# A change to a kernel

A Trainium2 kernel in Tile for eight cores. Each change is traced through the code before it is run; then its result is given, and at the end why.

## The inputs

From the reference program:

~~~python
D_MODEL = 1024
BATCH = 1
SEQ = 512
DEPTH = 1
N_Q_HEADS = 16
N_KV_HEADS = 2
HEAD_DIM = 64
Q_GROUP = N_Q_HEADS // N_KV_HEADS
WINDOW = 128
BLOCK = 128
ATTN_W = N_Q_HEADS * HEAD_DIM
KV_W = N_KV_HEADS * HEAD_DIM
N_BUCKETS = 32
MAX_DISTANCE = 128
LRU_W = D_MODEL
LRU_BLOCKS = 8
LRU_BW = LRU_W // LRU_BLOCKS
CONV_W = 4
LRU_C = 8.0
N_EXPERTS = 16
N_GROUPS = 4
EXPERTS_PER_GROUP = N_EXPERTS // N_GROUPS
TOP_K = 2
EXPERT_FF = 512
ALPHA = (2 * DEPTH) ** 0.25
BETA = (8 * DEPTH) ** -0.25
LN_EPS = 1e-5
IN_SPLITS = (ATTN_W, KV_W, KV_W, LRU_W, LRU_W, D_MODEL, D_MODEL)
IN_W = sum(IN_SPLITS)
kernel_name = "hybrid_swa_rglru_grouped_moe_deepnorm_adaln"
~~~

The reference program's inputs, by name, type and shape, before any split over the cores:

~~~text
x: bfloat16 [1, 512, 1024]
c: bfloat16 [1, 1024]
ada_w: bfloat16 [1, 1024, 6144]
ada_b: bfloat16 [1, 6144]
w_in: bfloat16 [1, 1024, 5376]
attn_sink: bfloat16 [1, 16]
rel_bias: bfloat16 [32, 16]
conv_w: bfloat16 [1, 4, 1024]
conv_b: bfloat16 [1, 1024]
lru_wa: bfloat16 [1, 8, 128, 128]
lru_ba: bfloat16 [1, 1024]
lru_wx: bfloat16 [1, 8, 128, 128]
lru_bx: bfloat16 [1, 1024]
lru_lambda: bfloat16 [1, 1024]
w_out: bfloat16 [1, 1024, 1024]
ln1_g: bfloat16 [1, 1024]
ln1_b: bfloat16 [1, 1024]
router_w: bfloat16 [1024, 16]
router_b: bfloat16 [16]
moe_w_gate: bfloat16 [1, 16, 1024, 512]
moe_w_up: bfloat16 [1, 16, 1024, 512]
moe_w_down: bfloat16 [1, 16, 512, 1024]
ln2_g: bfloat16 [1, 1024]
ln2_b: bfloat16 [1, 1024]
~~~

## The kernel

This version passes the check below.

~~~python
import contextlib
import math
import numpy as np
import ml_dtypes
from concourse import bass, mybir
from concourse.libnrt import ArmIdentity, fabric_of
F32 = mybir.dt.float32
BF = mybir.dt.bfloat16
I32 = mybir.dt.int32
ALU = mybir.AluOpType
AF = mybir.ActivationFunctionType
AX = mybir.AxisListType
ET = mybir.EngineType
ALL = ("core_a", "core_b", "hbm")
GRP = [list(range(8))]
ALPHA = 2.0 ** 0.25
EPS = 1e-5
NB = 32
def input_shard_spec():
    return {
        "c": (None, ALL),
        "ada_w": (None, ALL, None),
        "attn_sink": (None, ALL),
        "rel_bias": (None, ALL),
        "conv_w": (None, None, ALL),
        "conv_b": (None, ALL),
        "lru_wa": (None, ALL, None, None),
        "lru_ba": (None, ALL),
        "lru_wx": (None, ALL, None, None),
        "lru_bx": (None, ALL),
        "lru_lambda": (None, ALL),
        "ln2_g": (None, ALL),
        "ln2_b": (None, ALL),
        "moe_w_gate": (None, "core_a", None, "hbm"),
        "moe_w_up": (None, "core_a", None, "hbm"),
        "moe_w_down": (None, "core_a", "hbm", None),
    }
def _bucket(dist):
    me = NB // 2
    d = np.maximum(dist, 0)
    df = np.maximum(d, 1).astype(np.float32)
    large = me + (np.log(df / me) / math.log(128 / me) * (NB - me)).astype(np.int32)
    large = np.minimum(large, NB - 1)
    return np.where(d < me, d, large).astype(np.int32)
def _consts():
    p = np.arange(128)
    ident = np.eye(128).astype(ml_dtypes.bfloat16)
    anti = ident[::-1]
    tri = (p[:, None] < p[None, :]).astype(ml_dtypes.bfloat16)
    base = np.tile((np.array([0, 511, 512, 1023]) - 256) * np.array([1, -1, 1, -1]), (128, 4))
    sign = np.tile(np.array([1, -1, 1, -1]), (128, 4))
    first = np.tile(np.array([3, 2, 1, 0], dtype=np.int32), (128, 4)).view(np.float32)
    j = np.arange(8)
    pcol = p[:, None] + 128 * j[None, :] - np.where(j < 4, 256, 767)[None, :]
    cf = np.concatenate([base, sign, first, pcol], 1).astype(np.float32)
    oh = np.zeros((128, 128))
    dist = 127 - p
    oh[_bucket(dist), p] = 1
    cb = np.concatenate([anti, tri, cf.view(ml_dtypes.bfloat16)], 1)
    ident = np.concatenate([ident, oh.astype(ml_dtypes.bfloat16)], 1)
    return np.ascontiguousarray(ident), np.ascontiguousarray(cb)
def kernel(tc, ins, outs):
    nc = tc.nc
    V, S, G, T = nc.vector, nc.scalar, nc.gpsimd, nc.tensor
    id_np, cb_np = _consts()
    d_id = nc.inline_tensor(id_np, name="c_id")
    d_cb = nc.inline_tensor(cb_np, name="c_all")
    with contextlib.ExitStack() as st:
        sb = st.enter_context(tc.sbuf_pool(name="sb", bufs=1))
        pm = st.enter_context(tc.psum_pool(name="pm", bufs=4))
        pd = st.enter_context(tc.psum_pool(name="pd", bufs=4))
        dr = st.enter_context(tc.tile_pool(name="dr", bufs=1, space=bass.MemoryType.DRAM))
        st.enter_context(tc.manual_schedule(engines={ET.PE, ET.Activation, ET.DVE, ET.Pool, ET.SP}))
        cnt = [0]
        shared = {"snd2": "snd", "R2": "uT", "oall": "Y", "PT": "adaw", "X": "xs", "ax1": "tr", "z2": "ti",
                  "zg": "th", "zc": "w2"}
        def t(shape, dt=F32, name=None):
            return sb.tile(shape, dt, name=name, tag=shared.get(name, name))
        def pmt(shape=(128, 512), dt=F32):
            cnt[0] += 1
            return pm.tile(list(shape), dt, name=f"pm{cnt[0]}", tag="pm")
        def pdt(shape=(128, 512), dt=F32):
            cnt[0] += 1
            return pd.tile(list(shape), dt, name=f"pd{cnt[0]}", tag="pd")
        def sync_dep(later, earlier):
            tc.add_manual_dep(later.ins, earlier.ins.name,
                              mybir.DependencyInfo(mybir.DependencyClass.Sync, mybir.DependencyReason.DATA), reason="load pacing")
        ident_oh = t([128, 256], BF, "ident")
        ident, oh32 = ident_oh[:, 0:128], ident_oh[0:32, 128:256]
        ccol = t([128, 1], BF, "ccol")
        lamc = t([128, 1], BF, "lamc")
        prow = t([48, 128], BF, "prow")
        prow2 = t([23, 128], BF, "prow2")
        adaw = t([128, 6144], BF, "adaw")
        xs = t([128, 4, 1024], BF, "xs")
        wa = t([128, 128], BF, "wa")
        wx = t([128, 128], BF, "wx")
        rel = t([32, 2], BF, "rel")
        sinkb = t([128, 2], BF, "sinkb")
        cb = t([128, 368], BF, "cb")
        rwb = t([128, 8, 16], BF, "rwb")
        rbb = t([128, 16], BF, "rbb")
        lnr = t([128, 4, 128], BF, "lnr")
        cact = t([128, 4], F32, "cact")
        zerow = t([128, 512], BF, "zerow")
        maa = t([128, 8, 16], F32, "maa")
        V.memset(cact[:], 0.0)
        S.activation(cact[:, 3:4], cact[:, 3:4], AF.Tanh)
        for a in range(2):
            nc.sync.dma_start(out=adaw[:, 1024 * a:1024 * a + 1024], in_=ins["ada_w"][0, :, 1024 * a:1024 * a + 1024])
        S.dma_start(out=ccol[:], in_=ins["c"][:, :].rearrange("o p -> p o"))
        S.dma_start(out=prow[0:48, :], in_=ins["ada_b"][:, :].rearrange("o (r p) -> (o r) p", p=128))
        S.dma_start(out=ident_oh[:], in_=d_id[:, :])
        V.memset(zerow[:], 0.0)
        first = contextlib.ExitStack()
        cc1 = first.enter_context(tc.collective(replica_groups=GRP, shared_outs=[maa[:]], sems=1))
        nc.sync.dma_start(out=lamc[:], in_=ins["lru_lambda"][:, :].rearrange("o p -> p o"))
        pieces = (range(0, 2), range(2, 3), range(3, 4))
        def xload(r):
            return nc.sync.dma_start(out=xs[:, r[0]:r[-1] + 1, :], in_=ins["x"][0, 128 * r[0]:128 * r[-1] + 128, :].rearrange("(a p) f -> p a f", p=128))
        xload(pieces[0])
        xload(pieces[1])
        nc.sync.dma_start(out=prow2[22:23, :], in_=ins["lru_bx"][:, :])
        pid = nc.sync.partition_id()
        quad = pid // 4
        G.dma_start(out=rel[:], in_=ins["rel_bias"][:, :])
        G.dma_start(out=prow2[16:20, :], in_=ins["conv_w"][0, :, :])
        G.dma_start(out=prow2[20:21, :], in_=ins["conv_b"][:, :])
        G.dma_start(out=prow2[21:22, :], in_=ins["lru_ba"][:, :])
        anti = cb[:, 0:128]
        tri = cb[:, 128:256]
        cf = cb[:, 256:368].bitcast(F32)
        base4 = cf[:, 0:16]
        sign4 = cf[:, 16:32]
        first4 = cb[:, 256:368].bitcast(I32)[:, 32:48]
        pcol = cf[:, 48:56]
        onesb = t([128, 128], BF, "onesb")
        qz = t([128, 2, 512], BF, "qz")
        vz = t([128, 4, 2, 128], BF, "vz")
        lxp = t([128, 515], BF, "lxp")
        erow = t([2, 384], BF, "erow")
        onesf = t([128, 128], F32, "onesf")
        V.memset(erow[:], -1e30)
        V.memset(onesb[:], 1.0)
        V.memset(onesf[:], 1.0)
        V.memset(lxp[:, 0:3], 0.0)
        warm0 = pmt()
        def heat(n, dst):
            for i in range(n):
                T.matmul(dst[:], zerow[:, 0:128], zerow[:], start=True, stop=True)
        pidT = T.partition_id()
        heat(5, warm0)
        V.memset(vz[:], 0.0)
        V.memset(qz[64:128, :, :], 0.0)
        S.activation(cact[:, 0:1], ccol[:], AF.Tanh, scale=0.5)
        V.tensor_scalar(cact[:, 1:2], cact[:, 0:1], 0.5, 0.5, ALU.mult, ALU.add)
        V.tensor_tensor(cact[:, 2:3], cact[:, 1:2], ccol[:], ALU.mult)
        chl = t([128, 2], BF, "chl")
        V.tensor_copy(chl[:, 0:1], cact[:, 2:3])
        V.tensor_tensor(chl[:, 1:2], cact[:, 2:3], chl[:, 0:1], ALU.subtract)
        mod = t([128, 48], F32, "mod")
        def mod_part(lo, hi, nm):
            n = hi - lo
            ps = pmt([128, n, 2])
            for j in range(n):
                mm = T.matmul(ps[:, j, :], adaw[:, 128 * (lo + j):128 * (lo + j + 1)], chl[:], start=True, stop=True)
            part = t([128, n], F32, "mp" + nm)
            return part, V.tensor_reduce(part[:], ps[:, :, :], AX.X, ALU.add), mm
        px = [pdt([128, 2, 512], BF) for _ in range(4)]
        def xtrans(h):
            for k in range(8):
                for a in pieces[h]:
                    T.transpose(px[k // 2][:, k % 2, 128 * a:128 * a + 128], xs[:, a, 128 * k:128 * k + 128], ident)
        part1, red1, mm1 = mod_part(0, 16, "a")
        sp = t([128, 4], F32, "sp")
        V.tensor_scalar(sp[:, 0:1], lamc[:], -1.0, 0.0, ALU.mult, ALU.max)
        V.scalar_tensor_tensor(sp[:, 1:2], lamc[:], 0.0, sp[:, 0:1], ALU.max, ALU.add)
        S.activation(sp[:, 2:3], sp[:, 1:2], AF.Exp, scale=-1.0)
        S.activation(sp[:, 2:3], sp[:, 2:3], AF.Ln, bias=1.0)
        S.activation(cact[:, 3:4], cact[:, 3:4], AF.Tanh)
        inc1 = cc1.remote_dma_broadcast_einops(maa[:], part1[:], remote_sem=cc1.sems[0], repeat="R p f -> S p R f")
        cc1.wait_inc(cc1.sems[0], inc1, acquire=[maa[:]])
        first.close()
        ma2 = t([128, 8, 32], F32, "mab")
        second = contextlib.ExitStack()
        cc2 = second.enter_context(tc.collective(replica_groups=GRP, shared_outs=[ma2[:]], sems=1))
        heat(3, warm0)
        pp = pmt([128, 48], BF)
        T.transpose(pp[:, :], prow[:, :], ident[0:48, 0:48])
        adab = t([128, 48], F32, "adab")
        V.tensor_copy(adab[:], pp[:, :])
        pe_ = pmt([2, 128])
        T.matmul(pe_[:, :], rel[:], oh32, start=True, stop=True)
        V.tensor_copy(erow[:, 128:256], pe_[:, :])
        e_d = dr.tile([2, 384], BF, name="e_d")
        G.dma_start(out=e_d[:, :], in_=erow[:])
        xtrans(0)
        win = ins["w_in"]
        def wload(name, off, width=128, w=None):
            w = t([128, 8, width], BF, name) if w is None else w
            i = nc.sync.dma_start(out=w[:, :, :], in_=win[0, :, bass.ds(off, width)].rearrange("(k p) f -> p k f", p=128))
            return w, i
        sync_dep(xload(pieces[2]), mm1)
        w_lx = [t([128, 4, 128], BF, f"w_lx{h}") for h in range(2)]
        for h in range(2):
            i_x = nc.sync.dma_start(out=w_lx[h][:], in_=win[0, 512 * h:512 * h + 512, bass.ds(pid * 128 + 1280, 128)].rearrange("(k p) f -> p k f", p=128))
            sync_dep(i_x, red1)
        nc.sync.dma_start(out=prow2[0:8, :], in_=ins["ln1_g"][:, :].rearrange("o (r p) -> (o r) p", p=128))
        nc.sync.dma_start(out=prow2[8:16, :], in_=ins["ln1_b"][:, :].rearrange("o (r p) -> (o r) p", p=128))
        w_q, _ = wload("w_q", pid * 128)
        w_kv = t([128, 8, 128], BF, "w_kv")
        wload("", 1024 + quad * 64, 64, w_kv[:, :, 0:64])
        wload("", 1152 + quad * 64, 64, w_kv[:, :, 64:128])
        w_lg, _ = wload("w_lg", 2304 + pid * 128)
        Bt = t([128, 2, 256], BF, "Bt")
        row = e_d[0:1, 0:256]
        nc.sync.dma_start(out=Bt[:], in_=bass.AP(row.tensor, row.offset, [[1, 128], [384, 2], [1, 256]]))
        nc.sync.dma_start(out=adaw[:, 2048:6144], in_=ins["ada_w"][0, :, 2048:6144])
        w_gb, _ = wload("w_gb", 4352 + pid * 128)
        w_ga, _ = wload("w_ga", 3328 + pid * 128)
        wor = t([128, 1024], BF, "worr")
        nc.sync.dma_start(out=wor[:], in_=ins["w_out"][0, bass.ds(pid * 128, 128), :])
        half = (pid // 2) % 2
        wg = t([128, 4, 8, 256], BF, "wg")
        wu = t([128, 4, 8, 256], BF, "wu")
        wd = t([128, 4, 2, 1024], BF, "wd")
        todo = [(w, g, i) for i in range(2) for w in "gud" for g in (1, 0)]
        heavy = []
        def load_experts(n, after=None):
            for m in range(n):
                w, g, i = todo.pop(0)
                e = bass.ds(half * 2 + (4 * g + i), 1)
                if w == "d":
                    d = nc.sync.dma_start(out=wd[:, 2 * g + i], in_=ins["moe_w_down"][0, e, :, :].rearrange("o (f p) d -> p (o f) d", p=128))
                else:
                    dst, nm = (wg, "moe_w_gate") if w == "g" else (wu, "moe_w_up")
                    d = nc.sync.dma_start(out=dst[:, 2 * g + i], in_=ins[nm][0, e, :, :].rearrange("o (k p) f -> p (o k) f", p=128))
                if len(heavy) >= 3:
                    sync_dep(d, heavy[-3])
                if after is not None and m < 3:
                    sync_dep(d, after)
                heavy.append(d)
        G.dma_start(out=cb[:], in_=d_cb[:, :])
        G.dma_start(out=sinkb[:], in_=ins["attn_sink"][0, :].partition_broadcast(128))
        G.dma_start(out=wa[:], in_=ins["lru_wa"][0, 0, :, :])
        G.dma_start(out=wx[:], in_=ins["lru_wx"][0, 0, :, :])
        pidG = G.partition_id()
        G.dma_start(out=rwb[:], in_=ins["router_w"][:, :].rearrange("(r p) e -> p r e", p=128))
        G.dma_start(out=rbb[:], in_=ins["router_b"][:].partition_broadcast(128))
        iota = t([128, 512], BF, "iota")
        G.iota(iota[:], pattern=[[1, 512]], base=-256, channel_multiplier=0, allow_small_or_imprecise_dtypes=True)
        axn = t([128, 4, 128], F32, "axn")
        G.tensor_scalar(axn[:], xs[:, :, bass.ds(pidG * 128, 128)], ALPHA, 0.0, ALU.mult, ALU.add)
        xtrans(1)
        xtrans(2)
        V.tensor_reduce(mod[:, 0:16], maa[:].rearrange("p r f -> p f r"), AX.X, ALU.add)
        V.tensor_tensor(mod[:, 0:16], mod[:, 0:16], adab[:, 0:16], ALU.add)
        sc1 = t([128, 8], F32, "sc1")
        V.tensor_scalar(sc1[:], mod[:, 8:16], 1.0, None, ALU.add)
        uT = t([128, 8, 512], BF, "uT")
        for k in range(8):
            src = px[k // 2][:, k % 2, :]
            if k in (2, 3, 6):
                S.activation(uT[:, k, :], src, AF.Identity, bias=mod[:, k:k + 1], scale=sc1[:, k:k + 1])
            else:
                V.tensor_scalar(uT[:, k, :], src, sc1[:, k:k + 1], mod[:, k:k + 1], ALU.mult, ALU.add)
        def proj(w):
            ps = pdt()
            for k in range(8):
                T.matmul(ps[:, :], w[:, k, :], uT[:, k, :], start=(k == 0), stop=(k == 7))
            return ps
        p_lx = pdt()
        for k in range(8):
            T.matmul(p_lx[:, :], w_lx[k // 4][:, k % 4, :], uT[:, k, :], start=(k == 0), stop=(k == 7))
        S.copy(lxp[:, 3:515], p_lx[:, :])
        pp2 = pmt([128, 23], BF)
        T.transpose(pp2[:, :], prow2[:, :], ident[0:23, 0:23])
        pc = t([128, 23], F32, "pc")
        V.tensor_copy(pc[:], pp2[:, :])
        cvw, cvb, ln1g, ln1b = pc[:, 16:20], pc[:, 20:21], pc[:, 0:8], pc[:, 8:16]
        hba = t([128, 2], F32, "hba")
        V.tensor_scalar(hba[:], pc[:, 21:23], 0.5, None, ALU.mult)
        xcf = t([128, 512], F32, "xcf")
        xc = t([128, 512], BF, "xc")
        V.tensor_scalar(xcf[:], lxp[:, 0:512], cvw[:, 0:1], cvb, ALU.mult, ALU.add)
        for j in range(1, 4):
            V.scalar_tensor_tensor(xc[:] if j == 3 else xcf[:], lxp[:, j:j + 512], cvw[:, j:j + 1], xcf[:], ALU.mult, ALU.add)
        p_q = proj(w_q)
        S.mul(qz[0:64, 0, :], p_q[0:64, :], 0.125)
        S.mul(qz[0:64, 1, :], p_q[64:128, :], 0.125)
        identf = t([128, 128], F32, "identf")
        S.copy(identf[:], ident)
        V.tensor_tensor(sp[:, 3:4], sp[:, 0:1], sp[:, 2:3], ALU.add)
        k2 = t([128, 1], F32, "k2")
        V.tensor_scalar(k2[:], sp[:, 3:4], -4.0, None, ALU.mult)
        nk2 = t([128, 1], F32, "nk2")
        V.tensor_scalar(nk2[:], sp[:, 3:4], 2.0, None, ALU.mult)
        V.tensor_copy(Bt[:, :, 0], sinkb[:])
        p_kv = pdt()
        p_ri = [pdt(), pdt()]
        for k in range(8):
            T.matmul(p_kv[:, :], w_kv[:, k, :], uT[:, k, :], start=(k == 0), stop=(k == 7))
            if k in (4, 5):
                T.matmul(p_ri[k - 4][:, :], (wa, wx)[k - 4][:], xc[:], start=True, stop=True)
        tr = t([128, 512], F32, "tr")
        S.activation(tr[:], p_ri[0][:, :], AF.Tanh, bias=hba[:, 0:1], scale=0.5)
        th = t([128, 512], F32, "th")
        S.activation(th[:], tr[:], AF.Tanh, bias=nk2[:], scale=nk2[:])
        ti = t([128, 512], F32, "ti")
        S.activation(ti[:], p_ri[1][:, :], AF.Tanh, bias=hba[:, 1:2], scale=0.5)
        aa = t([128, 512], F32, "aa")
        S.activation(aa[:], tr[:], AF.Exp, bias=k2[:], scale=k2[:])
        kT = t([128, 512], BF, "kT")
        V.tensor_copy(kT[:], p_kv[:, :])
        hs = t([128, 512], BF, "hs")
        w2 = t([128, 512], F32, "w2")
        negm = t([128, 4, 2], F32, "negm")
        sums = t([128, 4, 2], F32, "sums")
        den = t([128, 4, 2], F32, "den")
        pr = t([128, 4, 2, 256], BF, "pr")
        ptT = t([128, 4, 4, 128], BF, "ptT")
        dgn = t([128, 4, 2, 128], BF, "dgn")
        def span(n):
            return (128, 0) if n == 0 else (256, 128 * (n - 1))
        def logits(n):
            w, ks = span(n)
            o = 1 if n == 0 else 0
            pl = pmt([128, 2, w + o])
            for h in range(2):
                if o:
                    T.matmul(pl[:, h, 0:1], anti, Bt[:, h, 0:1], start=True, stop=True, skip_group_check=True)
                T.matmul(pl[:, h, o:], anti, Bt[:, h, 256 - w:256], start=not o, stop=False, skip_group_check=True)
                T.matmul(pl[:, h, 1:], qz[:, h, 128 * n:128 * n + 128], kT[:, ks + 1 - o:ks + w], start=False, stop=True, skip_group_check=True)
            V.tensor_reduce(negm[:, n, :], pl[:, :, :], AX.X, ALU.max, negate=True)
            return pl
        def exps(n, pl):
            w = span(n)[0] + (n == 0)
            for h in range(2):
                S.activation(pr[:, n, h, 0:w], pl[:, h, :], AF.Exp, bias=negm[:, n, h:h + 1], accum_out=sums[:, n, h:h + 1])
        p_v = pdt([128, 4, 64], BF)
        p_lg = pdt()
        def proj_lg(r):
            for k in r:
                T.matmul(p_lg[:, :], w_lg[:, k, :], uT[:, k, :], start=(k == 0), stop=(k == 7))
        proj_lg(range(0, 4))
        for n in range(4):
            exps(n, logits(n))
        for a in range(4):
            T.transpose(p_v[:, a, :], kT[64:128, 128 * a:128 * a + 128], ident[64:128, 64:128])
        part2, red2, _ = mod_part(16, 48, "b")
        w_o = t([128, 8, 128], BF, "w_o")
        i_o = nc.sync.dma_start(out=w_o[:], in_=ins["w_out"][0, :, bass.ds(pid * 128, 128)].rearrange("(k p) f -> p k f", p=128))
        sync_dep(i_o, red2)
        load_experts(3, after=red2)
        inc2 = cc2.remote_dma_broadcast_einops(ma2[:], part2[:], remote_sem=cc2.sems[0], repeat="R p f -> S p R f")
        cc2.wait_inc(cc2.sems[0], inc2, acquire=[ma2[:]])
        second.close()
        proj_lg(range(4, 8))
        V.scalar_tensor_tensor(w2[:], ti[:], 1.0, xc[:], ALU.add, ALU.mult)
        V.reciprocal(den[:], sums[:])
        G.memset(pr[:, 1:4, :, 0], 0.0)
        for n in range(4):
            for h in range(2):
                if n >= 2:
                    G.tensor_scalar(dgn[:, n, h, :], ident, den[:, n, h:h + 1], 0.0, ALU.mult, ALU.add)
                else:
                    V.tensor_scalar(dgn[:, n, h, :], ident, den[:, n, h:h + 1], None, ALU.mult)
        V.scalar_tensor_tensor(w2[:], aa[:], 1.0, w2[:], ALU.add, ALU.mult)
        for h in range(2):
            V.tensor_copy(vz[:, :, h, 64 * h:64 * h + 64], p_v[:, :, :])
        Ee = t([128, 512], F32, "Ee")
        S.activation(Ee[:], th[:], AF.Sqrt, scale=0.25)
        for i in range(2):
            h = slice(256 * i, 256 * i + 256)
            (G if i else V).tensor_tensor(w2[:, h], w2[:, h], Ee[:, h], ALU.mult)
            V.tensor_tensor_scan(out=hs[:, h], data0=aa[:, h], data1=w2[:, h], initial=hs[:, 255:256] if i else 0.0, op0=ALU.mult, op1=ALU.add)
        Y = t([128, 8, 512], BF, "Y")
        lall = t([128, 8, 68], F32, "lall")
        zall = t([128, 8, 4], F32, "zall")
        third = contextlib.ExitStack()
        cc = third.enter_context(tc.collective(replica_groups=GRP, shared_outs=[Y[:], lall[:], zall[:]], sems=4))
        p_gb = proj(w_gb)
        V.tensor_reduce(mod[:, 16:48], ma2[:].rearrange("p r f -> p f r"), AX.X, ALU.add)
        V.tensor_tensor(mod[:, 16:48], mod[:, 16:48], adab[:, 16:48], ALU.add)
        for n in range(4):
            nh = span(n)[0] // 128
            pt = pmt([128, 4, 128])
            for h in range(2):
                for b in range(nh):
                    T.matmul(pt[:, 2 * h + b, :], pr[:, n, h, 128 * b + (n == 0):128 * b + 128 + (n == 0)], dgn[:, n, h, :], start=True, stop=True)
            src, dst = (pt[:, :, :], ptT[:, n]) if nh == 2 else (pt[:, 0::2, :], ptT[:, n, 0::2, :])
            if n % 2:
                S.copy(dst, src)
            else:
                V.tensor_copy(dst, src)
        lg = t([128, 512], BF, "lg")
        S.activation(lg[:], p_lg[:, :], AF.Gelu_apprx_tanh)
        gb = t([128, 512], BF, "gb")
        S.activation(gb[:], p_gb[:, :], AF.Tanh, scale=0.5)
        p_ga = proj(w_ga)
        ga = t([128, 512], BF, "ga")
        S.activation(ga[:], p_ga[:, :], AF.Tanh, scale=0.5)
        hg1 = t([128, 8], F32, "hg1")
        G.tensor_scalar(hg1[:], mod[:, 16:24], 0.5, 0.0, ALU.mult, ALU.add)
        own = t([128, 3], F32, "own")
        og2 = t([128, 1], F32, "og2")
        mask = t([128, 2, 16], F32, "mask")
        g2row = t([128, 128], F32, "g2row")
        sel = t([128, 8, 2, 16], BF, "sel")
        G.tensor_copy(own[:, 0:1], hg1[:, bass.ds(pidG, 1)])
        sAB = t([128, 2, 8], F32, "sAB")
        s21 = t([128, 8], F32, "s21")
        G.tensor_scalar(s21[:], mod[:, 32:40], 1.0, 1.0, ALU.add, ALU.mult)
        W1 = t([128, 8, 17], F32, "W1")
        G.memset(W1[:, :, 16:17], 1.0)
        G.tensor_tensor(sAB[:, 0, :], s21[:], ln1g, ALU.mult)
        G.tensor_tensor(W1[:, :, 0:16], rwb[:], sAB[:, 0, :].unsqueeze(2).to_broadcast([128, 8, 16]), ALU.mult)
        W1g = t([128, 8, 17], F32, "W1g")
        G.tensor_tensor(W1g[:], W1[:], hg1[:].unsqueeze(2).to_broadcast([128, 8, 17]), ALU.mult)
        W1p = t([128, 8, 2, 17], BF, "W1p")
        G.tensor_copy(W1p[:, :, 0, :], W1g[:])
        G.tensor_tensor(W1p[:, :, 1, :], W1g[:], W1p[:, :, 0, :], ALU.subtract)
        yaT = [pmt([128, 256]) for _ in range(2)]
        for n in range(4):
            w, ks = span(n)
            nh = w // 128
            for h in range(2):
                for b in range(nh):
                    T.matmul(yaT[n // 2][:, 128 * (n % 2):128 * (n % 2) + 128], vz[:, ks // 128 + b, h, :], ptT[:, n, 2 * h + b, :],
                             start=(h == 0 and b == 0), stop=(h == 1 and b == nh - 1))
        V.tensor_tensor(lg[:], hs[:], lg[:], ALU.mult)
        V.scalar_tensor_tensor(gb[:], gb[:], 1.0, lg[:], ALU.add, ALU.mult)
        p_g = pdt([128, 128])
        T.matmul(p_g[:, :], own[:, 0:1].to_broadcast([128, 128]), identf[:], start=True, stop=True)
        g1row = t([128, 128], F32, "g1row")
        S.copy(g1row[:], p_g[:, :])
        woT = t([128, 8, 128], BF, "woT")
        pws = []
        for r in range(2):
            pw = pdt([128, 4, 128], BF)
            for i in range(4):
                T.transpose(pw[:, i, :], wor[:, 512 * r + 128 * i:512 * r + 128 * i + 128], ident)
            pws.append(pw)
        pxo = pdt([128, 4, 128], BF)
        for a in range(4):
            T.transpose(pxo[:, a, :], xs[:, a, bass.ds(pidT * 128, 128)], ident)
        for r in range(2):
            S.copy(woT[:, 4 * r:4 * r + 4, :], pws[r][:, :, :])
        xTo = t([128, 4, 128], BF, "xTo")
        S.copy(xTo[:], pxo[:, :, :])
        y2 = t([128, 512], BF, "y2")
        if True:
            incy = []
            for i in range(2):
                h = slice(256 * i, 256 * i + 256)
                V.scalar_tensor_tensor(ga[:, h], ga[:, h], 1.0, yaT[i][:], ALU.add, ALU.mult)
                iy2 = V.tensor_tensor(y2[:, h], gb[:, h], ga[:, h], ALU.add)
                incy.append(cc.remote_dma_broadcast_einops(Y[:, :, h], y2[:, h], remote_sem=cc.sems[i], repeat="R p f -> S p R f"))
            aw = t([128, 17], F32, "aw")
            G.tensor_scalar(aw[:], W1[:, bass.ds(pidG, 1), :].rearrange("p o e -> p (o e)"), ALPHA, 0.0, ALU.mult, ALU.add)
            awp = t([128, 2, 17], BF, "awp")
            G.tensor_copy(awp[:, 0, :], aw[:])
            G.tensor_tensor(awp[:, 1, :], aw[:], awp[:, 0, :], ALU.subtract)
            gu = [pmt() for _ in range(4)]
            p_R = pdt([128, 17])
            for r in range(8):
                for i in range(2):
                    T.matmul(p_R[:, :], woT[:, r, :], W1p[:, r, i, :], start=(r == 0 and i == 0), stop=(r == 7 and i == 1))
            Rp = t([128, 2, 17], BF, "Rp")
            S.copy(Rp[:, 0, :], p_R[:, :])
            for h in range(2):
                V.tensor_tensor(w_o[:, 4 * h:4 * h + 4, :], w_o[:, 4 * h:4 * h + 4, :], g1row[:].unsqueeze(1).to_broadcast([128, 4, 128]), ALU.mult)
                if h == 0:
                    V.tensor_tensor(Rp[:, 1, :], p_R[:, :], Rp[:, 0, :], ALU.subtract)
            S.preload_act_table_set("natural_log_exp_and_others")
            p_l = pdt([128, 4, 17])
            heat(1, gu[0])
            zn = []
            def add_x(a):
                zn.append(pdt([128, 128]))
                T.matmul(zn[a][:, :], identf[:], axn[:, a, :], start=True, stop=False, skip_group_check=True)
            for a in range(3):
                add_x(a)
            for a in range(4):
                for i in range(2):
                    T.matmul(p_l[:, a, :], xTo[:, a, :], awp[:, i, :], start=(i == 0), stop=False, skip_group_check=True)
                for i in range(2):
                    T.matmul(p_l[:, a, :], y2[:, 128 * a:128 * a + 128], Rp[:, i, :], start=False, stop=(i == 1), skip_group_check=True)
            lpart = t([128, 68], F32, "lpart")
            V.tensor_copy(lpart[:], p_l[:, :, :].rearrange("p a f -> p (a f)"))
            incl = cc.remote_dma_broadcast_einops(lall[:], lpart[:], remote_sem=cc.sems[2], repeat="R p f -> S p R f")
            for i in range(2):
                cc.wait_inc(cc.sems[i], incy[i], acquire=[Y[:, :, 256 * i:256 * i + 256]])
            G.tensor_tensor(sAB[:, 1, :], s21[:], ln1b, ALU.mult)
            G.tensor_tensor(sAB[:, 1, :], sAB[:, 1, :], mod[:, 24:32], ALU.add)
            WB = t([128, 8, 16], F32, "WB")
            G.tensor_tensor(WB[:], rwb[:], sAB[:, 1, :].unsqueeze(2).to_broadcast([128, 8, 16]), ALU.mult)
            G.tensor_copy(og2[:], mod[:, bass.ds(pidG + 40, 1)])
            G.tensor_copy(own[:, 1:3], sAB[:, :, bass.ds(pidG, 1)].rearrange("p a o -> p (a o)"))
            sA, sB = own[:, 1:2], own[:, 2:3]
            csum = t([128, 32], F32, "csum")
            V.tensor_reduce(csum[:, 0:16], W1[:, :, 0:16].rearrange("p r e -> p e r"), AX.X, ALU.add)
            V.tensor_reduce(csum[:, 16:32], WB[:].rearrange("p r e -> p e r"), AX.X, ALU.add)
            zss = t([128, 4], F32, "zss")
            jk = t([128, 128], F32, "jk")
            for a in range(4):
                if a == 2:
                    add_x(3)
                for k in range(8):
                    T.matmul(zn[a][:, :], Y[:, k, 128 * a:128 * a + 128], w_o[:, k, :], start=False, stop=(k == 7), skip_group_check=True)
                if a == 3:
                    p_c = gu[3][:, 0:32]
                    T.matmul(p_c, onesf[:], csum[:], start=True, stop=True)
                izs = S.activation(jk[:], zn[a][:, :], AF.Square, accum_out=zss[:, a:a + 1])
            incz = cc.remote_dma_broadcast_einops(zall[:], zss[:], remote_sem=cc.sems[3], repeat="R p f -> S p R f")
            cc.wait_inc(cc.sems[2], incl, acquire=[lall[:]])
            cc.wait_inc(cc.sems[3], incz, acquire=[zall[:]])
        third.close()
        load_experts(5, after=izs)
        heat(14, gu[1])
        red = t([128, 4, 17], F32, "red")
        V.tensor_reduce(red[:].rearrange("p a f -> p (a f)"), lall[:].rearrange("p r f -> p f r"), AX.X, ALU.add)
        nmu = t([128, 4], F32, "nmu")
        V.tensor_scalar(nmu[:], red[:, :, 16], -1.0 / 1024, None, ALU.mult)
        c12 = t([128, 32], F32, "c12")
        V.tensor_copy(c12[:, 0:16], p_c[:, 0:16])
        V.tensor_tensor(c12[:, 16:32], p_c[:, 16:32], rbb[:], ALU.add)
        mu2 = t([128, 4], F32, "mu2")
        V.tensor_tensor(mu2[:], nmu[:], nmu[:], ALU.mult)
        V.tensor_scalar(mu2[:], mu2[:], -EPS, None, ALU.add)
        L = t([128, 4, 16], F32, "L")
        for a in range(4):
            V.scalar_tensor_tensor(L[:, a, :], c12[:, 0:16], nmu[:, a:a + 1], red[:, a, 0:16], ALU.mult, ALU.add)
        gs_ = [128, 4, 4]
        ve = t([128, 4], F32, "ve")
        V.tensor_reduce(ve[:], zall[:].rearrange("p r f -> p f r"), AX.X, ALU.add)
        V.scalar_tensor_tensor(ve[:], ve[:], 1.0 / 1024, mu2[:], ALU.mult, ALU.subtract)
        V.tensor_scalar(ve[:], ve[:], EPS, None, ALU.max)
        rstd = t([128, 4], F32, "rstd")
        S.activation(rstd[:], ve[:], AF.Ln)
        S.activation(rstd[:], rstd[:], AF.Exp, scale=-0.5)
        heat(5, gu[2])
        iL = V.tensor_tensor(L[:], L[:], rstd[:].unsqueeze(2).to_broadcast([128, 4, 16]), ALU.mult)
        ntb = t([128, 4], F32, "ntb")
        V.tensor_tensor(ntb[:], nmu[:], rstd[:], ALU.mult)
        V.tensor_tensor(L[:], L[:], c12[:, 16:32].unsqueeze(1).to_broadcast([128, 4, 16]), ALU.add)
        Lg = L[:].rearrange("p a (g e) -> p (a g) e", g=4)
        hi = t([128, 16, 2], F32, "hi")
        V.tensor_tensor(hi[:], Lg[:, :, 0::2], Lg[:, :, 1::2], ALU.max)
        lo = t([128, 16, 2], F32, "lo")
        V.tensor_tensor(lo[:], Lg[:, :, 0::2], Lg[:, :, 1::2], ALU.min)
        m12 = t([128, 4, 2, 4], F32, "m12")
        h3, l3 = hi[:].rearrange("p (a g) i -> p a g i", a=4), lo[:].rearrange("p (a g) i -> p a g i", a=4)
        V.tensor_tensor(m12[:, :, 0, :], h3[:, :, :, 0], h3[:, :, :, 1], ALU.max)
        V.tensor_tensor(m12[:, :, 1, :], h3[:, :, :, 0], h3[:, :, :, 1], ALU.min)
        l2 = t([128, 4, 4], F32, "l2")
        V.tensor_tensor(l2[:], l3[:, :, :, 0], l3[:, :, :, 1], ALU.max)
        mx = t([128, 4], F32, "mx")
        V.tensor_reduce(mx[:], m12[:, :, 0, :], AX.X, ALU.max)
        V.tensor_tensor(m12[:, :, 1, :], m12[:, :, 1, :], l2[:], ALU.max)
        m12f = m12[:].rearrange("p a i g -> p a (i g)")
        imx = V.tensor_tensor(m12f, m12f, mx[:].unsqueeze(2).to_broadcast([128, 4, 8]), ALU.subtract)
        V.tensor_tensor(L[:], L[:], mx[:].unsqueeze(2).to_broadcast([128, 4, 16]), ALU.subtract)
        em = t([128, 4, 2, 4], F32, "em")
        S.activation(em[:].rearrange("p a i g -> p (a i g)"), m12[:].rearrange("p a i g -> p (a i g)"), AF.Exp)
        ex = t([128, 16, 4], F32, "ex")
        S.activation(ex[:].rearrange("p g e -> p (g e)"), L[:].rearrange("p a e -> p (a e)"), AF.Exp)
        tn = t([128, 4, 128], BF, "tn")
        for a in (2, 1, 3, 0):
            S.activation(tn[:, a, :], zn[a][:, :], AF.Identity, bias=ntb[:, a:a + 1], scale=rstd[:, a:a + 1])
        gs = t(gs_, F32, "gs")
        V.tensor_tensor(gs[:], em[:, :, 0, :], em[:, :, 1, :], ALU.add)
        gi = t(gs_, I32, "gi")
        V.scalar_tensor_tensor(gi[:], gs[:].bitcast(I32), -4, first4.rearrange("p (a g) -> p a g", a=4), ALU.bitwise_and, ALU.bitwise_or)
        rgs = t([128, 16], F32, "rgs")
        V.reciprocal(rgs[:], gs[:].rearrange("p a g -> p (a g)"))
        gf = gi[:].bitcast(F32)
        gm = t([128, 4], F32, "gm")
        V.tensor_reduce(gm[:], gf, AX.X, ALU.max)
        gr = ex[:].rearrange("p (a g) e -> p a g e", a=4)
        ge = t([128, 16, 4], F32, "ge")
        g4 = ge[:].rearrange("p (a g) e -> p a g e", a=4)
        V.tensor_tensor(g4, gr, em[:, :, 1, :].unsqueeze(3).to_broadcast([128, 4, 4, 4]), ALU.is_ge)
        ohg = t(gs_, BF, "ohg")
        V.tensor_tensor(ohg[:], gf, gm[:].unsqueeze(2).to_broadcast(gs_), ALU.is_equal)
        dn = [pdt() for _ in range(4)]
        p_rk, p_cn = dn[2][:, 0:16], dn[2][:, 16:20]
        T.matmul(p_rk, tri, ohg[:].rearrange("p a g -> p (a g)"), start=True, stop=False, skip_group_check=True)
        for a in range(3):
            T.matmul(dn[2][:, 4 * a + 4:16].rearrange("p (b g) -> p b g", g=4), onesb[:],
                     ohg[:, a:a + 1, :].to_broadcast([128, 3 - a, 4]), start=False, stop=(a == 2), skip_group_check=True)
        jk4 = t(gs_, F32, "jk4")
        V.tensor_tensor(jk4[:], ohg[:], base4.rearrange("p (a g) -> p a g", a=4), ALU.mult)
        ohs = t(gs_, F32, "ohs")
        V.tensor_tensor(ohs[:], ohg[:], sign4.rearrange("p (a g) -> p a g", a=4), ALU.mult)
        off = t([128, 4], F32, "off")
        V.tensor_reduce(off[:], jk4[:], AX.X, ALU.add)
        G.tensor_tensor(ge[:], ge[:], ex[:], ALU.mult)
        G.tensor_tensor(rgs[:], rgs[:], ohg[:].rearrange("p a g -> p (a g)"), ALU.mult)
        G.tensor_tensor(ge[:], ge[:], rgs[:].unsqueeze(2).to_broadcast([128, 16, 4]), ALU.mult)
        e2 = t([128, 4, 2, 4], F32, "e2")
        G.tensor_tensor(e2[:], g4[:, :, 0:2, :], g4[:, :, 2:4, :], ALU.add)
        einb = t([128, 16], BF, "einb")
        G.tensor_tensor(einb[:].rearrange("p (a e) -> p a e", a=4), e2[:, :, 0, :], e2[:, :, 1, :], ALU.add)
        pos = t([128, 4], F32, "pos")
        for a in range(4):
            V.scalar_tensor_tensor(jk4[:, a, :], p_rk[:, 4 * a:4 * a + 4], off[:, a:a + 1], ohs[:, a, :], ALU.add, ALU.mult, accum_out=pos[:, a:a + 1])
        P = t([128, 4, 2, 512], BF, "P")
        pab = t([128, 512], BF, "pab")
        S.activation(pab[:], iota[:], AF.Abs, bias=pos[:, 3:4], scale=-1.0)
        S.activation(P[:, 3, 0, :], pab[:], AF.Relu, bias=1.0, scale=-1.0)
        for a in range(4):
            V.tensor_scalar(P[:, a, 1, :], iota[:], pos[:, a:a + 1], -512.0, ALU.subtract, ALU.is_equal)
        for a in range(3):
            V.tensor_scalar(P[:, a, 0, :], iota[:], pos[:, a:a + 1], None, ALU.is_equal)
        snd = t([128, 8, 512], BF, "snd")
        X = t([128, 8, 512], BF, "X")
        with tc.collective(replica_groups=GRP, shared_outs=[X[:]], sems=1) as cc:
            (sx,) = cc.sems
            for q, banks, w in ((1, (dn[1], dn[3]), 256), (0, (dn[0], gu[0]), 192)):
                lo, hi = slice(0, w), slice(w, 512)
                for m, a in enumerate(range(4) if q else (3, 0, 1, 2)):
                    for pq, h in zip(banks, (lo, hi)):
                        T.matmul(pq[:, h], tn[:, a, :], P[:, a, q, h], start=(m == 0), stop=(m == 3))
                S.activation(snd[:, 4 * q:4 * q + 4, lo], banks[0][:, lo].unsqueeze(1).to_broadcast([128, 4, w]), AF.Identity, bias=sB, scale=sA)
                V.tensor_scalar(snd[:, 4 * q, hi], banks[1][:, hi], sA, sB, ALU.mult, ALU.add)
                isn = V.tensor_copy(snd[:, 4 * q + 1:4 * q + 4, hi], snd[:, 4 * q:4 * q + 1, hi].to_broadcast([128, 3, 512 - w]))
            for a in range(4):
                T.matmul(p_cn, onesb[:], ohg[:, a, :], start=(a == 0), stop=(a == 3))
            incx = cc.remote_dma_broadcast_einops(X[:], snd[:], remote_sem=sx, rearrange="R p S f -> S p R f")
            cc.wait_inc(sx, incx, acquire=[X[:]])
            p_dg = dn[2][:, 128:256]
            T.matmul(p_dg, og2[:].to_broadcast([128, 128]), identf[:], start=True, stop=True, skip_group_check=True)
        sync_dep(nc.sync.dma_start(out=lnr[:, 2, :], in_=ins["ln2_g"][0, :].partition_broadcast(128)), isn)
        sync_dep(nc.sync.dma_start(out=lnr[:, 3, :], in_=ins["ln2_b"][0, :].partition_broadcast(128)), isn)
        sync_dep(nc.sync.dma_start(out=lnr[:, 0, :], in_=ins["ln1_g"][0, bass.ds(pid * 128, 128)].partition_broadcast(128)), isn)
        sync_dep(nc.sync.dma_start(out=lnr[:, 1, :], in_=ins["ln1_b"][0, bass.ds(pid * 128, 128)].partition_broadcast(128)), isn)
        load_experts(len(todo), after=isn)
        ci = t([128, 4], I32, "ci")
        V.tensor_scalar(ci[:], p_cn, 1.0, None, ALU.max)
        cwb = t([128, 2, 512], BF, "cwb")
        half_T = (pidT // 2) % 2
        for i in range(2):
            pw = (dn[1], dn[3])[i]
            for a in range(4):
                T.matmul(pw[:, :], einb[:, bass.ds(half_T * 2 + (4 * a + i), 1)].to_broadcast([128, 128]),
                         P[:, a, bass.ds(pidT // 4, 1), :].rearrange("p o f -> p (o f)"), start=(a == 0), stop=(a == 3))
            (S.copy if i % 2 else V.tensor_copy)(cwb[:, i, :], pw[:, :])
        V.tensor_reduce(mask[:], identf[:].rearrange("p (q r i) -> p q i r", q=2, r=4), AX.X, ALU.add)
        S.copy(g2row[:], p_dg)
        for q in range(2):
            G.tensor_tensor(sel[:, :, q, :], mask[:, q:q + 1, :].to_broadcast([128, 8, 16]), g2row[:].rearrange("p (i c) -> p c i", c=8), ALU.mult)
        heat(1, dn[2])
        heat(1, dn[0])
        pb = gu[3][:].rearrange("p (a f) -> p a f", a=4)
        for a in range(4):
            T.matmul(pb[:, a, :], pos[:, a:a + 1].to_broadcast([128, 128]), identf[:], start=True, stop=True)
        posr = t([128, 2, 512], BF, "posr")
        V.tensor_scalar(posr[:, 0, :], gu[3][:], 0.0, None, ALU.add)
        V.tensor_scalar(posr[:, 1, :], gu[3][:], -511.0, None, ALU.add)
        _, n = nc.values_load_multi_w_load_instructions(
            ci[0:1, bass.ds((pidT // 4) * 2, 2)], engines=[ET.PE], min_val=1, max_val=512,
            skip_runtime_bounds_check_because="counts of 512 tokens, at least 1")
        r0, r1 = T.shape_register(0), T.shape_register(1)
        T.move_shape([r0, r1], [[(1, n[0])], [(-1, n[1])]])
        heat(3, gu[0])
        sg = t([128, 2, 512], BF, "sg")
        S.activation(sg[:, 0, 0:128], zerow[:, 0:128], AF.Silu)
        hh = t([128, 4, 512], BF, "hh")
        snd2 = t([128, 8, 512], BF, "snd2")
        def gpair(out, w, rhs, grp, start, stop):
            if grp:
                T.matmul(out[:, 511::-1].shape_from_register(r1), w, rhs[:, 511::-1].shape_from_register(r1),
                         start=start, stop=stop, skip_group_check=True)
            else:
                T.matmul(out[:].shape_from_register(r0), w, rhs.shape_from_register(r0),
                         start=start, stop=stop, skip_group_check=True)
        def gateup(e):
            for i, wt in ((0, wg), (1, wu)):
                b = gu[2 * (e % 2) + i]
                for grp in (1, 0):
                    for k in range(8):
                        gpair(b, wt[:, 2 * grp + e // 2, k, 128 * (e % 2):128 * (e % 2) + 128], X[:, k, :], grp, grp == 1 and k == 0, grp == 0 and k == 7)
            s_ = sg[:, e % 2, :]
            S.activation(s_, gu[2 * (e % 2)][:], AF.Silu)
            V.tensor_tensor(s_, s_, cwb[:, e // 2, :], ALU.mult)
            V.tensor_tensor(hh[:, e, :], s_, gu[2 * (e % 2) + 1][:], ALU.mult)
        def down(e, j, b):
            for grp in (1, 0):
                gpair(b, wd[:, 2 * grp + e // 2, e % 2, j::8], hh[:, e, :], grp, e == 0 and grp == 1, e == 3 and grp == 0)
        def evac(j, b):
            if j % 2:
                V.tensor_copy(snd2[:, j, :], b[:])
            else:
                S.copy(snd2[:, j, :], b[:])
        gateup(0)
        gateup(1)
        PT = t([128, 8, 512], BF, "PT")
        for j in range(4):
            V.tensor_scalar(PT[:, j, :], posr[:, j // 4, :], pcol[:, j:j + 1], None, ALU.is_equal)
        for j in range(4):
            down(0, j, dn[j])
        gateup(2)
        for j in range(4, 8):
            V.tensor_scalar(PT[:, j, :], posr[:, j // 4, :], pcol[:, j:j + 1], None, ALU.is_equal)
        for j in range(4):
            down(1, j, dn[j])
        ax1 = t([128, 4, 128], F32, "ax1")
        G.tensor_tensor(ax1[:], tn[:], lnr[:, 0:1, :].to_broadcast([128, 4, 128]), ALU.mult)
        G.tensor_tensor(ax1[:], ax1[:], lnr[:, 1:2, :].to_broadcast([128, 4, 128]), ALU.add)
        G.tensor_scalar(ax1[:], ax1[:], ALPHA, 0.0, ALU.mult, ALU.add)
        gateup(3)
        R2 = t([128, 8, 512], BF, "R2")
        fsl = t([128, 2, 4, 2, 4, 16], BF, "fsl")
        with tc.collective(replica_groups=GRP, shared_outs=[R2[:]], sems=2) as cc:
            def combine(h):
                return cc.remote_dma_broadcast_einops(R2[:, 4 * h:4 * h + 4, :], snd2[:, 4 * h:4 * h + 4, :], remote_sem=cc.sems[h],
                                                      rearrange="R (S i) c f -> S (R i) c f", sizes={"i": 16})
            for j in range(4):
                down(2, j, dn[j])
            for e in range(3):
                down(e, 4, gu[0])
            for j in range(4):
                down(3, j, dn[j])
                evac(j, dn[j])
            inca = combine(0)
            for e in range(3):
                down(e, 5, gu[1])
            for j in range(2):
                down(3, 4 + j, gu[j])
                evac(4 + j, gu[j])
            for j in range(2, 4):
                for e in range(4):
                    down(e, 4 + j, gu[j])
                evac(4 + j, gu[j])
            incb = combine(1)
            cc.wait_inc(cc.sems[0], inca, acquire=[R2[:, 0:4, :]])
            cc.wait_inc(cc.sems[1], incb, acquire=[R2[:, 4:8, :]])
        po = [pdt([128, 128]) for _ in range(4)]
        def unsort(h):
            for i2 in range(2):
                pf = pmt([128, 2, 4, 2, 16])
                for i in range(2):
                    for c in range(4):
                        T.matmul(pf[:, i, c, :, :], R2[:, 4 * h + c, 256 * i2 + 128 * i:256 * i2 + 128 * i + 128], sel[:, 4 * h + c, :, :], start=True, stop=True)
                for q in range(2):
                    (V.tensor_copy if i2 else S.copy)(fsl[:, q, 2 * i2:2 * i2 + 2, h, :, :], pf[:, :, :, q, :])
        def unperm(h, parts, a_):
            for a in a_:
                for i2, q in parts:
                    for i in range(2):
                        T.matmul(po[a][:].rearrange("p (i h c) -> p h i c", h=2, c=4)[:, h], PT[:, 4 * q + 2 * i2 + i, 128 * a:128 * a + 128],
                                 fsl[:, q, 2 * i2 + i, h, :, :].rearrange("p c i -> p i c"),
                                 start=(i2 == q == i == 0), stop=(i2 == q == i == 1), skip_group_check=True)
        S.preload_act_table_set("natural_log_exp_and_others")
        warm1 = pmt()
        heat(6, warm1)
        unsort(0)
        heat(1, warm1)
        A, B, C, D = (0, 0), (0, 1), (1, 0), (1, 1)
        unperm(0, (A,), range(4))
        unperm(0, (B, C, D), range(0, 3))
        unsort(1)
        unperm(0, (B, C, D), range(3, 4))
        unperm(1, (A,), range(4))
        unperm(1, (B,), range(4))
        unperm(1, (C, D), range(4))
        z2 = t([128, 4, 128], F32, "z2")
        st2 = t([128, 2, 4], F32, "st2")
        sall = t([128, 8, 8], F32, "sall")
        zg = t([128, 4, 128], F32, "zg")
        jk2 = t([128, 128], F32, "jk2")
        sr = t([128, 8], F32, "sr")
        v2 = t([128, 4], F32, "v2")
        rs2 = t([128, 4], F32, "rs2")
        ns = t([128, 4], F32, "ns")
        with tc.collective(replica_groups=GRP, shared_outs=[sall[:]], sems=1) as cc:
            (s,) = cc.sems
            for a in range(4):
                V.scalar_tensor_tensor(z2[:, a, :], po[a][:], 1.0, ax1[:, a, :], ALU.mult, ALU.add, accum_out=st2[:, 0, a:a + 1])
                if a < 3:
                    S.activation(jk[:], z2[:, a, :], AF.Square, accum_out=st2[:, 1, a:a + 1])
            V.scalar_tensor_tensor(jk2[:], z2[:, 3, :], 1.0, z2[:, 3, :], ALU.mult, ALU.mult, accum_out=st2[:, 1, 3:4])
            inc = cc.remote_dma_broadcast_einops(sall[:], st2[:].rearrange("p a b -> p (a b)"), remote_sem=s, repeat="R p f -> S p R f")
            cc.wait_inc(s, inc, acquire=[sall[:]])
        oall = t([128, 4, 8, 128], BF, "oall")
        zc = t([128, 4, 128], F32, "zc")
        with tc.collective(replica_groups=GRP, shared_outs=[oall[:]], sems=8) as cc:
            V.tensor_tensor(zg[:], z2[:], lnr[:, 2:3, :].to_broadcast([128, 4, 128]), ALU.mult)
            V.tensor_reduce(sr[:], sall[:].rearrange("p r f -> p f r"), AX.X, ALU.add)
            V.scalar_tensor_tensor(v2[:], sr[:, 0:4], 2.0 ** -20, sr[:, 0:4], ALU.mult, ALU.mult)
            V.scalar_tensor_tensor(v2[:], sr[:, 4:8], 1.0 / 1024, v2[:], ALU.mult, ALU.subtract)
            V.tensor_scalar(v2[:], v2[:], 0.0, EPS, ALU.max, ALU.add)
            S.activation(rs2[:], v2[:], AF.Ln)
            S.activation(rs2[:], rs2[:], AF.Exp, scale=-0.5)
            V.tensor_scalar(ns[:], sr[:, 0:4], -1.0 / 1024, None, ALU.mult)
            def center(a):
                V.scalar_tensor_tensor(zc[:, a, :], lnr[:, 2, :], ns[:, a:a + 1], zg[:, a, :], ALU.mult, ALU.add)
            for a in (0, 2):
                center(a)
                center(a + 1)
                for b in (a, a + 1):
                    V.scalar_tensor_tensor(oall[:, b, 0, :], zc[:, b, :], rs2[:, b:b + 1], lnr[:, 3, :], ALU.mult, ALU.add)
            fabric = fabric_of("TRN2")
            for arm in tc.SwitchCoreId(engines=[ET.Pool, ET.Activation, ET.SP], n=128):
                chip = [ArmIdentity(arm - arm % 8 + i, n=128) for i in range(8)]
                (dst,) = [i.pa for i in chip if i.logical % 8 == 0]
                me, r = arm.pa, arm.logical % 8
                reach = fabric.reachable_engines(me.rid, me.se_id, dst.rid, dst.se_id)
                lanes = [i for i in range(16) if reach >> i & 1][:8]
                mask = sum(1 << i for i in lanes)
                for a in range(4 if r else 0):
                    cc.remote_dma(oall[:, a, r, :], oall[:, a, 0, :], remote_sem=cc.sems[2 * a + r // 4], pid=dst.pnc, routing_id=dst.rid, dma_engine_mask=mask)
                if r == 0:
                    cc.wait_entry_barrier(synchronizes=[])
                    for i in range(8):
                        cc.wait_inc(cc.sems[i], 32 if i % 2 else 24, acquire=[oall[:, i // 2, 4 * (i % 2):4 * (i % 2) + 4]])
                    for i in (0, 2, 1, 4, 3, 6, 5, 7):
                        a, o = i // 2, i % 2
                        (nc.sync if o else nc.scalar).dma_start(out=outs[0][0, 128 * a:128 * a + 128, 512 * o:512 * o + 512],
                                                                in_=oall[:, a, 4 * o:4 * o + 4].rearrange("p r f -> p (r f)"))
~~~

## The check

Each version is built for the chip and then run in the instruction-level simulator with its race detector on. The run must end, and the outputs must be finite and agree with the reference within bounds. A version can fail by a data race, a semaphore race, a deadlock, NaN or inf, wrong values, a read of memory that it has not written, or a refusal by the build. The simulator fills memory that was never written with NaN and refuses most reads of bytes that still belong to an earlier tile. Tile gives a tile its slot at its first write; tiles of one tag take their slots in the order in which the code first writes them, while other ready work may be reordered; a deadlock over slots is found when the kernel is built.

## Change 1, to the kernel above

~~~diff
--- before.py
+++ after.py
@@ -650,8 +650,6 @@
         S.copy(g2row[:], p_dg)
         for q in range(2):
             G.tensor_tensor(sel[:, :, q, :], mask[:, q:q + 1, :].to_broadcast([128, 8, 16]), g2row[:].rearrange("p (i c) -> p c i", c=8), ALU.mult)
-        heat(1, dn[2])
-        heat(1, dn[0])
         pb = gu[3][:].rearrange("p (a f) -> p a f", a=4)
         for a in range(4):
             T.matmul(pb[:, a, :], pos[:, a:a + 1].to_broadcast([128, 128]), identf[:], start=True, stop=True)
@@ -663,7 +661,7 @@
             skip_runtime_bounds_check_because="counts of 512 tokens, at least 1")
         r0, r1 = T.shape_register(0), T.shape_register(1)
         T.move_shape([r0, r1], [[(1, n[0])], [(-1, n[1])]])
-        heat(3, gu[0])
+        heat(5, gu[0])
         sg = t([128, 2, 512], BF, "sg")
         S.activation(sg[:, 0, 0:128], zerow[:, 0:128], AF.Silu)
         hh = t([128, 4, 512], BF, "hh")
~~~

### Trace

1. The hunks.
 - Hunk 1 removes `heat(1, dn[2])` and `heat(1, dn[0])`. Each was one matmul of `zerow` over all 512 fp32 columns of its bank.
 - Hunk 2 turns `heat(3, gu[0])` into `heat(5, gu[0])`, which adds two zero matmuls over all 512 columns of `gu[0]`. No tag, semaphore, shape or index changes.

2. Hunk 2: does a longer warm-up destroy a live value in `gu[0]`? `gu[0]` last held `pq[:, 192:512]` of the q=0 pass, read by `V.tensor_scalar(snd[:, 4 * q, hi], banks[1][:, hi], ...)`. The three earlier heats already overwrote that bank, and Tile orders the write after the read. The next writer is `gateup(0)`, whose first matmul has start=True. Operands keep shapes 128x128 and 128x512 bf16, with 512 fp32 output in one bank. The two additions change time only; this closes.

3. Hunk 1, order: do slots move? The first writes of the `dn` tiles are `T.matmul(p_rk, ...)` for `dn[2]`, then the snd loop for `dn[1]`, `dn[3]`, `dn[0]`. The removed heats came later, so first-write order is unchanged. The reads that the heats followed were `pos` from `p_rk`, `ci` from `p_cn`, `g2row` from `p_dg` and the snd evacuation from `dn[0]`. Their next overwriter is now `down(0, j, dn[j])`, on tiles Tile still tracks. No race follows.

4. Hunk 1, bytes: which columns of `dn[0]` and `dn[2]` does anything else write?
 - `dn[0]`: the q=0 pass has `(dn[0], gu[0]), 192`, so lo = 0:192 goes to `dn[0]` and hi = 192:512 to `gu[0]`. Columns 192:512 of `dn[0]` get nothing here.
 - `dn[2]`: `p_rk` is 0:16, `p_cn` 16:20, `p_dg` 128:256. Columns 20:128 and 256:512 get nothing.
 - `dn[1]`, `dn[3]`: the `cwb` loop's `T.matmul(pw[:, :], ...)` covers 0:512.
 The removed heats were the only full-width writes of banks 0 and 2.

5. Does `down` fill the gap? `gpair` with grp=1 writes `out[:, 511::-1].shape_from_register(r1)`, that is n[1] columns down from 511. With grp=0 it writes n[0] columns up from 0. `T.move_shape([r0, r1], [[(1, n[0])], [(-1, n[1])]])` fixes those widths. For e = 0, grp=1, start=True clears the written bits of the bank; the Trainium skill's PSUM page says bits only, not data, so the middle columns are not made zero. Trips e = 1, 2 and 3 touch the same n[0] and n[1] columns.

6. How large are n[0] and n[1]? `ohg` picks a group for each of 512 tokens, and a quad takes two of the four counts through `ci[0:1, bass.ds((pidT // 4) * 2, 2)]`, with a floor of 1. The four raw counts sum to 512 when each token has one winner; `first4` puts distinct low bits 3, 2, 1, 0 into the compared values, so there are no ties. An even split gives n = (128, 128): `dn[0]` is written at 0:192 and 384:512, leaving 192:384; `dn[2]` leaves 256:384.

7. Could a lucky split cover `dn[0]` on all cores? A quad covers it only if max(192, n[0]) + n[1] reaches 512, so either n[0]+n[1] is at least 512 or n[1] is at least 320. A quad that meets this leaves at most 192 raw tokens for the other, whose two counts (floors included) cannot meet either condition. At least one quad of four cores always keeps a gap.

8. Who reads the gap? `evac(0, dn[0])` runs `S.copy(snd2[:, j, :], b[:])` over all 512 columns, and `evac(2, dn[2])` does the same. The gap in `dn[0]` was never written under this tile; the slot, one of four with tag `pd`, earlier served tiles such as `zn` and `px`. So the copy reads bytes of an earlier tile or never-written bytes, which the simulator refuses. Were it let through, `snd2` would carry them into `R2`, `fsl` and the contraction with `PT`, where zero times NaN stays NaN.

9. Do the `gu` banks share the fault? `gu[1]` has `heat(14, gu[1])`, `gu[2]` has `heat(5, gu[2])`, `gu[3]` is filled by `pb`, and `gu[0]` by its heat. The full-width Silu and multiply reads are covered, and `down(e, 4 + j, gu[j])` reuses filled banks.

10. Forecast: the removed lines look like warm-up but were the zero fill of `dn[0]` and `dn[2]`. The first fault is the full-width `evac(0, dn[0])` on any core with a gap, certain on every schedule; `evac(2, dn[2])` comes next. NaN ranks behind it as a consequence. The expected failure is a read of unwritten or earlier-tile PSUM.

Verdict before the run: it reads memory that it has not written, or goes out of bounds (chance of passing: 3 in 100).

### Result

The version read memory that it had not written, or went out of bounds.

~~~text
concourse.bass_interp.WorkerFailure: Worker process crashed during simulation: 1 (exit code 1), 2 (exit code 1), 3 (exit code 1), 4 (exit code 1), 5 (exit code 1), 6 (exit code 1), 7 (exit code 1), 8 (exit code 1)
Worker 1 raised RuntimeError: Attempt to read data for psum tensor pd44_805 (id: 44) accessed memory that's potentially conflicting with
- pd16_375 (line 84, id: 16)
- pd31_580 (line 84, id: 31)
~~~

## Trying a fix

Step 8 found this. Counting `pmt`/`pdt` calls, `pd44_805` is `dn[0]`, `pd16_375` is `p_lg`, and `pd31_580` is `pws[0]`. A repair must supply zeros across `dn[0]` before `down`, and across `dn[2]` for the same slip. Placing them behind `heat(5, gu[0])` keeps both hunks.

~~~diff
--- before.py
+++ after.py
@@ -663,4 +663,6 @@
         T.move_shape([r0, r1], [[(1, n[0])], [(-1, n[1])]])
         heat(5, gu[0])
+        heat(1, dn[2])
+        heat(1, dn[0])
         sg = t([128, 2, 512], BF, "sg")
         S.activation(sg[:, 0, 0:128], zerow[:, 0:128], AF.Silu)
~~~

Both banks are written over all 512 columns before `down(0, j, dn[j])`, so the full-width copies read zeros in the middle. The fills come after the reads of `p_cn`, `p_dg` and the q=0 result, and Tile orders them behind those reads. First writes keep their order, so no slot moves. Two more matmuls behind the register load can only shift time. A second fault hidden by this one is unlikely. Chance of passing: 95 in 100.

The patched version passed the check.

The run confirms that filling `dn[0]` and `dn[2]` ends the refused read; it tested both fills together, and the patched version was not run on a chip. This is a cure: the stale columns are overwritten. It gives up part of the change, since the two removed matmuls return at a later place, beside five on `gu[0]`. "A repair must supply zeros" is too strong: another finite full-width write would do. Filling before `pb` also works, as in the kernel above.

## Why change 1 failed

The rule that decides the case is the one the check states: the simulator refuses most reads that touch bytes that still belong to earlier tiles, and the full-width copy in `evac` is such a read. It holds for every column that a read takes, whether or not the values matter later. Before the change, the two single heats protected the full-width reads in `evac`: they wrote each bank whole after its last partial use and before `down`.

On a chip (not run) the result likely stands. Gap columns are slots no token owns; `unsort` keeps slots apart, and `PT` is zero in those rows. The two named tiles hold finite data, and zero times finite is zero, so only the checker objects in `dn[0]`.

The trace in hindsight. Steps 4 to 7 and the full-width read named in step 8 decided it. The gaps 192:384 and 256:384 for an even split and the 320 bound recount correctly.

Step 8 is false in "or never-written bytes": the four `px` tiles, [128, 2, 512] bf16, are 2048 bytes each and were fully transposed into all four `pd` slots, so the old bytes are other tiles' data. Hence step 10's "NaN ranks behind it as a consequence" is false too: the named leftovers are finite. `sel` multiplies them by zero where the slot belongs to a token of the other quad, and `PT` does so in rows that no token owns.

The result settles which kind of stale read occurs in `dn[0]`. The second fault, `evac(2, dn[2])`, does not appear in the printed message, which is worker 1's alone; the patched version fills `dn[2]` as well, so no run shows that fault by itself.

To carry over. When a write to a tile is removed, even one that looks like a dummy, list which bytes the remaining writers cover before each later read of that tile, with run-time widths counted, and compare them with what that read takes.
